# Two-layer network: HGRN mixer, gated convolution, and two grouped mixture-of-experts blocks

A Trainium2 kernel in Tile, and a series of changes to it. Each change is traced through the code, then its result is given.

The kernel keeps 256 tokens in two `[P, NT, D]` tiles and runs `hgrn`, `moe`, `conv` and a second `moe` in turn. Weight blocks arrive by DMA in ring slots, and `Quarters` splits them into high and low float32r parts that the TensorE projections consume four quarters at a time. In `hgrn` Python generators interleave a main chain of projections with a `decay(b)` side generator, which builds score tiles `am` level by level, and with `mix(b)`, which multiplies them with `vv`, applies the gate in `og` and leaves `m[b]` for `out_proj`. PSUM is divided into eight banks: four under "oa", two under "pj" and two under "sc". The order of the code under `tc.manual_schedule()`, tracked tile accesses and the slot counts of each tag order the engines.

## The inputs

The reference program's inputs, by name, type and shape:

~~~text
x: float32 [1, 256, 1024]
hg_w_in: float32 [1, 1024, 5120]
hg_lb_logits: float32 [2, 2, 1024]
hg_norm_w: float32 [1, 128]
hg_w_out: float32 [1, 1024, 1024]
cv_w_in: float32 [1, 1024, 3072]
cv_w: float32 [1, 3, 1024]
cv_w_out: float32 [1, 1024, 1024]
ln_g: float32 [2, 2, 1024]
ln_b: float32 [2, 2, 1024]
moe_w_group: float32 [2, 1024, 4]
moe_b_group: float32 [2, 4]
moe_w_expert: float32 [2, 1024, 32]
moe_b_expert: float32 [2, 32]
moe_w_up: float32 [2, 32, 1024, 1024]
moe_w_down: float32 [2, 32, 512, 1024]
~~~

## The kernel

This version passes the check below. Parts that the changes do not touch are left out, as marked.

~~~python
from collections import deque
from contextlib import ExitStack
import concourse.bass as bass
import concourse.tile as tile
from concourse import mybir
from concourse._compat import with_exitstack
from concourse.masks import make_identity
F32 = mybir.dt.float32
F32R = mybir.dt.float32r
I32 = mybir.dt.int32
U8 = mybir.dt.uint8
AF = mybir.ActivationFunctionType
ALU = mybir.AluOpType
AX = mybir.AxisListType
P = 128
D = 1024
T = 256
NT = 2
KD = 8
H = 8
NE = 32
NG = 4
EG = 8
CAP = 32
ALPHA = 4.0 ** 0.25
LN_EPS = 1e-5
BIG = 1.5e38
FAR = 4096.0
RMS_EPS = 1e-6
MOE0_SLOTS = (2, 2, 2, 2, 1, 1, 4, 4, 4, 1, 1, 1, 3, 1, 3, 1, 1, 1, 3, 3, 3)
R1 = 9
R2 = 4
R3 = 5
R4 = 3
@with_exitstack
def kernel_body(
    ctx: ExitStack,
    tc: tile.TileContext,
    x: bass.AP,
    hg_w_in: bass.AP,
# ... lines 41 to 55 left out
):
    nc = tc.nc
    act, dve, pool, pe = nc.scalar, nc.vector, nc.gpsimd, nc.tensor
    const = ctx.enter_context(tc.tile_pool(name="const", bufs=1))
    pers = ctx.enter_context(tc.tile_pool(name="pers", bufs=1))
    small = ctx.enter_context(tc.tile_pool(name="small", bufs=2))
    ring1 = ctx.enter_context(tc.tile_pool(name="ring1", bufs=R1))
    psum = ctx.enter_context(tc.tile_pool(name="psum", bufs=2, space=bass.MemoryType.PSUM))
    ctx.enter_context(tc.manual_schedule())
    def bank(tag, bufs=2):
        return psum.tile([P, 512], F32, name=tag, tag=tag, bufs=bufs)
    ring = deque([ring1] * R1)
    def load(src, parts=1, between=None, queue=nc.sync):
        w = ring[0].tile([P, 2048], F32, name="w")
        ring.rotate(-1)
        k = src.shape[1]
        n = k // parts
        for i in range(0, k, n):
            queue.dma_start(w.rearrange("p (k c) -> p k c", k=k)[:, i:i + n], src[:, i:i + n])
            if between and not i:
                between()
        return w
    def load_halves(srcs):
        ws = []
        for _ in srcs:
            ws.append(ring[0].tile([P, 2048], F32, name="w"))
            ring.rotate(-1)
        for f in range(2):
            for w, s in zip(ws, srcs):
                for j in range(2):
                    fs = slice(f * 512, f * 512 + 512)
                    nc.sync.dma_start(w.rearrange("p (j c) -> p j c", j=2)[:, j, fs], s[:, j, fs])
        yield ws
    def without(pool_):
        rest = [p for p in ring if p is not pool_]
        ring.clear()
        ring.extend(rest)
    def cols(w, c0):
        return w.rearrange("(k p) c -> p k c", p=P)[:, :, c0:c0 + 256]
    def rows(w, r0):
        return w[r0:r0 + 256].rearrange("(a p) f -> p a f", p=P)
    xa = pers.tile([P, NT, D], F32, name="xa")
    xb = pers.tile([P, NT, D], F32, name="xb")
    def load_x(f):
        for t in range(NT):
            fs = slice(f * 512, f * 512 + 512)
            nc.sync.dma_start(xa[:, t, fs], x[0, t * P:(t + 1) * P, fs])
    ident = const.tile([P, P], F32, name="ident")
    make_identity(nc, ident)
    def keep_warm(n, tag="sc"):
        ps = bank(tag)
        for _ in range(n):
            pe.matmul(ps[:, 0:P], ident, ident, start=True, stop=True)
    keep_warm(9)
    ones = const.tile([P, P], F32, name="ones")
    dve.memset(ones, 1.0)
    before = const.tile([P, P], F32, name="before")
    pool.affine_select(out=before, in_=ones, pattern=[[1, P]], compare_op=ALU.is_gt, fill=0.0,
                       base=0, channel_multiplier=-1)
    slot = const.tile([P, CAP], F32, name="slot")
    pool.iota(slot, pattern=[[1, CAP]], base=0, channel_multiplier=0, allow_small_or_imprecise_dtypes=True)
    rank4 = const.tile([P, NG], F32, name="rank4")
    pool.iota(rank4, pattern=[[-1, NG]], base=NG, channel_multiplier=0, allow_small_or_imprecise_dtypes=True)
    dve.scalar_tensor_tensor(before, ident, FAR, before, ALU.mult, ALU.add)
    far = const.tile([1, NT * NE], F32, name="far")
    dve.memset(far, -FAR)
    top = const.tile([P, NT, 8], F32, name="top")
    dve.memset(top, 2.0 * BIG)
    thr = const.tile([P, 7], F32, name="thr")
    pool.iota(thr, pattern=[[CAP, 7]], base=CAP, channel_multiplier=0, allow_small_or_imprecise_dtypes=True)
    mhalf = const.tile([P, 4], F32, name="mhalf")
    pool.memset(mhalf, -0.5)
    fold = const.tile([P, 36], F32, name="fold")
    dve.tensor_tensor(fold, ident[:, 0:36], ident[:, 64:100], ALU.add)
    warm = const.tile([P, 1], F32, name="warm")
    act.activation(warm, ones[:, 0:1], AF.Tanh)
    load_x(0)
    par = const.tile([P, P], F32, name="par")
# ... lines 134 to 136 left out
    parT = const.tile([P, 64], F32, name="parT")
    lnT = const.tile([P, 96], F32, name="lnT")
    def lng(i):
        return lnT[:, 8 * i:8 * i + 8]
    def lnb(i):
        return lnT[:, 32 + 8 * i:40 + 8 * i]
    lbl = parT[:, 0:32].rearrange("p (l n) -> p l n", l=2)
    convw = lnT[:, 64:88].rearrange("p (j k) -> p j k", j=3)
    nwh = const.tile([P, 1], F32, name="nwh")
    fa = const.tile([P, 16], F32, name="fa")
    fb = const.tile([P, 16], F32, name="fb")
    ka = const.tile([P, 16], F32, name="ka")
    kb = const.tile([P, 16], F32, name="kb")
    def parameters():
# ... lines 151 to 154 left out
        lb4 = const.tile([P, 4, 16], F32, name="lb4")
# ... lines 156 to 167 left out
    wr = const.tile([P, KD, 64], F32, name="wr")
    pool.memset(wr, 0.0)
    br = const.tile([1, 36], F32, name="br")
    cb = const.tile([P, 36], F32, name="cb")
    def load_norms():
        par = const.tile([P, P], F32, name="par")
        nc.sync.dma_start(par[0:32], ln_g.rearrange("l i (k p) -> (l i k) p", p=P))
        nc.sync.dma_start(par[32:64], ln_b.rearrange("l i (k p) -> (l i k) p", p=P))
        nc.sync.dma_start(par[64:88], cv_w[0].rearrange("j (k p) -> (j k) p", p=P))
        return par
    def turn_norms(par):
        pp = bank("sc")
        pe.transpose(pp[:, 0:88], par[0:88], ident[0:88, 0:88])
        act.copy(lnT[:, 0:88], pp[:, 0:88])
    def load_router(l):
        w, b = wr, br
        nc.sync.dma_start(w[:, :, 0:4], moe_w_group[l].rearrange("(k p) g -> p k g", p=P))
        nc.sync.dma_start(w[:, :, 4:36], moe_w_expert[l].rearrange("(k p) g -> p k g", p=P))
        nc.sync.dma_start(b[:, 0:4], moe_b_group[l:l + 1])
        nc.sync.dma_start(b[:, 4:36], moe_b_expert[l:l + 1])
    def router(l, wb):
        w, b = wr, br
        i = 2 * l
        sh = [P, KD, 64]
        wb = wb().rearrange("p (k n) -> p k n", k=KD)
        r = small.tile([P, 64], F32, name="wsum", bufs=1)
        dve.tensor_tensor(wb, w, lnb(i)[:, :, None].to_broadcast(sh), ALU.mult)
        dve.tensor_reduce(r, wb.rearrange("p k n -> p n k"), AX.X, ALU.add)
        yield
        ps = bank("sc")
        pe.matmul(ps[:, 0:36], ones, r[:, 0:36], start=True, stop=False)
        pe.matmul(ps[:, 0:36], ones[0:1, :], b, start=False, stop=True)
        act.copy(cb, ps[:, 0:36])
        dve.tensor_tensor(w, w, lng(i)[:, :, None].to_broadcast(sh), ALU.mult)
        r = small.tile([P, 64], F32, name="wsum", bufs=1)
        dve.tensor_reduce(r, w.rearrange("p k n -> p n k"), AX.X, ALU.add)
        yield
        ps = bank("sc")
        pe.matmul(ps[:, 0:64], ones, r, start=True, stop=True)
        yield
        r = small.tile([P, 64], F32, name="wsum", bufs=1)
        dve.tensor_scalar(r, ps[:, 0:64], -1.0 / D, None, ALU.mult)
        dve.tensor_tensor(w, w, r[:, None, :].to_broadcast(sh), ALU.add)
    def transpose_x(src, evac, together=1):
        for k0 in range(0, KD // 2, together):
            vs = [bank("oa", 4).rearrange("p (k t) -> p k t", k=2) for _ in range(together)]
            for t in range(NT):
                for n, v in enumerate(vs):
                    for a in range(2):
                        k = 2 * (k0 + n) + a
                        pe.transpose(v[:, a, t * P:(t + 1) * P], src[:, t, k * P:(k + 1) * P], ident)
            for n, v in enumerate(vs):
                evac(k0 + n, v)
                yield
    def split(hi, lo, src, eng=None):
        act.activation(hi, src, AF.Copy)
        (eng or dve).tensor_tensor(lo, src, hi.bitcast(F32), ALU.subtract)
    class Quarters:
        def __init__(self, pool_, srcs, last=(0, 1, 2, 3), first=False, ahead=4, between=None, lo_on=(0, 1, 0, 1)):
            self.pool, self.srcs, self.ahead = pool_, iter(srcs), ahead
            self.left, self.last, self.between, self.lo_on = len(srcs), last, between, lo_on
            self.todo, self.done = [], []
            self.first = first
        def emit(self):
# ... lines 232 to 243 left out
            hi = self.pool.tile([P, 512], F32R, name="whi", bufs=5)
            lo = self.pool.tile([P, 512], F32R, name="wlo", bufs=5)
# ... lines 246 to 249 left out
        def take(self):
            while len(self.done) < self.ahead + 1 and (n := len(self.done)) is not None:
                self.emit()
                if len(self.done) == n:
                    break
            return self.done.pop(0)
    def proj_w(ps, xtl, ws):
        xt, xl = xtl
        for q in range(4):
            hi, lo = ws.take()
            hv = hi.rearrange("p (k c) -> p k c", k=2)
            lv = lo.rearrange("p (k c) -> p k c", k=2)
            for m in range(2):
                o = ps[:, m * T:(m + 1) * T]
                cs = slice(m * P, (m + 1) * P)
                for j in range(2):
                    k = 2 * q + j
                    pe.matmul(o, hv[:, j, cs], xt[:, k], start=k == 0 and m == 0, stop=False, skip_group_check=True)
                    pe.matmul(o, hv[:, j, cs], xl[:, k], start=False, stop=False, skip_group_check=True)
                    pe.matmul(o, lv[:, j, cs], xt[:, k], start=False, stop=k == KD - 1, skip_group_check=True)
            yield
    def proj_x(ps, xtl, ws):
        xt, xl = xtl
        for q in range(4):
# ... lines 274 to 284 left out
            yield
    def run(g):
        for _ in g:
            pass
    def chain(*gens):
        for g in gens:
            yield from g
    class Side:
        def __init__(self, gen, n, d, due=0, first=None):
            self.gen, self.n, self.d, self.due, self.first = gen, n, d, due, first or (lambda: None)
        def weave(self, main, after=None):
            for i, _ in enumerate(main):
                self.first()
                self.due += self.n
                while self.due >= self.d:
                    self.due -= self.d
                    next(self.gen, None)
                if after:
                    after(i)
        def finish(self):
            run(self.gen)
    BY_BLOCK = ((0, 0), (0, 1), (1, 0), (1, 1))
    BY_HALF = ((0, 0), (1, 0), (0, 1), (1, 1))
    def out_proj(oa, c, mh, ml, ws):
        for a, f in BY_HALF if c == 3 else BY_BLOCK:
            hv, lv = ws.take()
            for t in range(NT):
                ts = slice(t * P, (t + 1) * P)
                o = oa[t][f]
                pe.matmul(o, mh[:, a, ts], hv, start=c == 0 and a == 0, stop=False)
                pe.matmul(o, mh[:, a, ts], lv, start=False, stop=False)
                pe.matmul(o, ml[:, a, ts], hv, start=False, stop=c == 3 and a == 1)
            yield
    def stat_tiles():
        return small.tile([P, NT, 2, 6], F32, name="st")
    def stats(st):
        mv = small.tile([P, NT, 2], F32, name="mv")
        rs = small.tile([P, NT], F32, name="rs")
        for t in range(NT):
            dve.bn_aggr(mv[:, t], st[:, t])
        pool.tensor_scalar(rs, mv[:, :, 1], LN_EPS, None, ALU.add)
        pool.tensor_tensor(rs, rs, mhalf[:, 0:NT], ALU.pow)
        return mv, rs
    def less_mean(mv, rs):
        nm = small.tile([P, NT], F32, name="nm")
        dve.scalar_tensor_tensor(nm, mv[:, :, 0], -1.0, rs, ALU.mult, ALU.mult)
        return nm
    def row_bcast(v, scale, f, dg):
        dg = dg.rearrange("p (k c) -> p k c", k=4)
        dve.scalar_tensor_tensor(dg, ident[:, None, :].to_broadcast([P, 4, P]), scale,
                                 v[:, 4 * f:4 * f + 4, None].to_broadcast([P, 4, P]), ALU.mult, ALU.mult)
        ps = bank("sc")
        pe.matmul(ps, ones, dg.rearrange("p k c -> p (k c)"), start=True, stop=True)
        return ps
    def finish_mixer(dst, src, oa, out):
        st = stat_tiles()
        for f in range(2):
            next(out)
            next(out)
            fs = slice(f * 512, f * 512 + 512)
            for t in range(NT):
                dve.scalar_tensor_tensor(dst[:, t, fs], src[:, t, fs], ALPHA, oa[t][f], ALU.mult, ALU.add)
            for t in range(NT):
                dve.bn_stats(st[:, t, f], dst[:, t, fs])
        run(out)
        return st
    def pools(left, name, n):
        return [left.enter_context(tc.tile_pool(name=f"{name}{k}", bufs=2, reuse_waits="tile")) for k in range(n)]
    KINDS = (32, 16, 8, 4, 2, 1)
    def hgrn(src, left):
        w_in = hg_w_in[0]
        vam = left.enter_context(tc.tile_pool(name="vam", bufs=1))
        pm, px, pw, pj, pl = pools(left, "hg", 5)
        xtl = [p.tile([P, KD, T], F32R, name=n, bufs=1) for p, n in ((px, "xt"), (pl, "xl"))]
        rec = ExitStack()
        rc = rec.enter_context(tc.tile_pool(name="rec", bufs=2, side="right"))
        def x_evac(k2, v):
            ks = slice(2 * k2, 2 * k2 + 2)
            split(xtl[0][:, ks], xtl[1][:, ks], v)
        def qf(b):
            return [cols(w_in, D * z + 256 * b) for z in range(3)]
        vs = [cols(w_in, 3 * D + 256 * c) for c in range(4)]
        gs = [cols(w_in, 4 * D + 256 * c) for c in range(4)]
        order = qf(0) + vs[0:2] + qf(1) + vs[2:4] + qf(2) + gs[0:1] + qf(3) + gs[1:4]
        order += [rows(hg_w_out[0], 256 * c) for c in range(4)]
        ws = Quarters(pw, order, (0, 2, 1, 3), first=True, ahead=0,
                      between=lambda: load_x(1), lo_on=(0, 0, 0, 0))
        vv = vam.tile([P, NT, D], F32, name="vv")
        kmask = rc.tile([P, len(KINDS), P], U8, name="kmask", bufs=1)
        og = xb
        QK, later = {}, []
        def forget():
            if later:
                k, f, tv, n = later.pop(0)
                act.activation(f, tv, AF.Identity, bias=fb[:, n:n + 1], scale=fa[:, n:n + 1])
                act.activation(k, tv, AF.Identity, bias=kb[:, n:n + 1], scale=ka[:, n:n + 1])
        def project(b):
            ps = bank("pj")
            yield from proj_w(ps, xtl, ws)
            qq = rc.tile([P, 2, 2, T], F32, name="qq")
            kk = rc.tile([P, 2, 2, T], F32, name="kk")
            tt = rc.tile([P, 2, 2, T], F32, name="tt")
            QK[b] = qq, kk, tt
            th = pj.tile([P, 512], F32, name="th")
            act.activation(th, ps, AF.Tanh, scale=0.5)
            q0 = qq[:, 0].rearrange("p h t -> p (h t)")
            dve.scalar_tensor_tensor(q0, th, 1.0, ps, ALU.add, ALU.mult)
            for d in range(2):
                ps = bank("pj")
                yield from proj_w(ps, xtl, ws)
                th = pj.tile([P, 512], F32, name="th")
                act.activation(th, ps, AF.Tanh, scale=0.5)
                for h in range(2):
                    later.append((kk[:, d, h], tt[:, 1 - d, h], th[:, h * T:(h + 1) * T], 8 * d + 2 * b + h))
        ams = {}
        def firsts(kk, h):
            kc = rc.tile([P, 2, T], F32, name="kc")
            kb0 = kk[:, 0, 0, 0:1]
            act.copy(kc.rearrange("p hd (n s r) -> p (hd n) s r", s=2, r=h),
                     bass.AP(tensor=kb0.tensor, offset=kb0.offset,
                             ap=[kb0.ap[0], [2 * h, T // h], [2 * T + h, 2], [1, h]]))
            return kc
        def decay(b):
            qq, kk, tt = QK[b]
            while later:
                forget()
            am = vam.tile([P, 2, NT, T], F32, name="am", bufs=4)
            ams[b] = am
            dst = am.rearrange("p hd j (k i) -> p hd j k i", k=2)
            def diag(rows_, cs):
                base = am[rows_, 0, 0, cs]
                return bass.AP(tensor=base.tensor, offset=base.offset,
                               ap=[base.ap[0], [NT * T, 2], [T + P, NT], list(base.ap[-1])])
            def scores(ps, kv):
                for hd in range(2):
                    for j in range(NT):
                        o = (hd * NT + j) * P
                        js = slice(j * P, (j + 1) * P)
                        yield ps[:, o:o + P], kv[:, hd, js], hd, js
            ks = rc.tile([P, 2, T], F32, name="ks", bufs=1)
            dve.tensor_tensor(ks, kk[:, 0], kk[:, 1], ALU.add)
            ps = bank("oa", 4)
            for o, kx, hd, js in scores(ps, ks):
                pe.matmul(o, kx, qq[:, 0, hd, js], start=True, stop=True)
            act.copy(diag(slice(0, P), slice(0, P)), ps.rearrange("p (hd j i) -> p hd j i", hd=2, j=NT))
            dve.tensor_tensor(qq[:, 1], qq[:, 0], tt[:, 1], ALU.mult)
            dve.tensor_tensor(qq[:, 0], qq[:, 0], tt[:, 0], ALU.mult)
            kc = firsts(kk, 1)
            yield
            tcur = tt
            for h in (1, 2, 4, 8, 16, 32, 64, 128):
                ps = bank("oa", 4)
                v = ps.rearrange("p (hd j i) -> p hd j i", hd=2, j=NT)
                if h == 128:
                    for hd in range(2):
                        for j in range(NT):
                            pe.matmul(v[:, hd, j], kk[:, j, hd, j * P:j * P + P],
                                      qq[:, 1 - j, hd, (1 - j) * P:(1 - j) * P + P], start=True, stop=True)
                    for j in range(NT):
                        act.copy(dst[:, :, j, 1 - j], v[:, :, j])
                    return
                def both(a, hd, o):
                    base = a[:, 0, hd, o:o + 1]
                    return bass.AP(tensor=base.tensor, offset=base.offset,
                                   ap=[base.ap[0], [2 * h, (P if hd is not None else 4 * P) // (2 * h)],
                                       [2 * T + h, 2], [1, h]])
                for o, kx, hd, js in scores(ps, kc):
                    pe.matmul(o, kx, both(qq, hd, js.start), start=True, stop=True)
                nb = T // (2 * h)
                def diagonal(a):
                    base = a[:, 0, 0, 0:1]
                    return bass.AP(tensor=base.tensor, offset=base.offset,
                                   ap=[base.ap[0], [2 * T + h, 2], [2 * h, 2 * nb], [1, h]])
                def factors(d):
                    base = tcur[:, 0, 0, 0:1]
                    o, step = (1, 4 * nb - 1) if d else (4 * nb + 1, -4 * nb - 1)
                    return bass.AP(tensor=base.tensor, offset=base.offset + o,
                                   ap=[base.ap[0], [step, 2], [2, 2 * nb], [0, h]])
                dve.tensor_tensor(diagonal(kk), diagonal(kk), factors(0), ALU.mult)
                if h < 64:
                    kc = firsts(kk, 2 * h)
                dve.tensor_tensor(diagonal(qq), diagonal(qq), factors(1), ALU.mult)
                if h < 64:
                    tn = rc.tile([P, 2, 2, nb], F32, name=f"tt{2 * h}", bufs=1)
# ... lines 469 to 471 left out
                if h == 64:
                    for s in range(2):
                        r = slice(s * 64, s * 64 + 64)
                        act.copy(diag(r, slice(64 - s * 64, P - s * 64)), v[r, :, :, 64 - s * 64:P - s * 64])
                else:
                    dve.copy_predicated(diag(slice(0, P), slice(0, P)),
                                        kmask[:, KINDS.index(h), None, None, :].to_broadcast([P, 2, NT, P]), v)
                yield
        def values(c):
            ps = bank("pj")
            yield from proj_x(ps, xtl, ws)
            act.copy(vv[:, :, 256 * c:256 * c + 256], ps.rearrange("p (t f) -> p t f", t=NT))
        def mix(b):
            am = ams[b]
            ps = bank("sc")
            v = ps.rearrange("p (t hd f) -> p t hd f", t=NT, hd=2)
            for t in range(NT):
                for hd in range(2):
                    cs = slice((2 * b + hd) * P, (2 * b + hd + 1) * P)
                    for j in range(NT):
                        pe.matmul(v[:, t, hd], am[:, hd, j, t * P:(t + 1) * P], vv[:, j, cs],
                                  start=j == 0, stop=j == NT - 1)
            sq = pj.tile([P, NT, 2, P], F32, name="sq", tag="th")
            act.activation(sq, v, AF.Square)
            yield
            ss = small.tile([P, NT, 2], F32, name="ss")
            dve.tensor_reduce(ss, sq, AX.X, ALU.add)
            pool.tensor_scalar(ss, ss, 1.0 / P, RMS_EPS, ALU.mult, ALU.add)
            pool.tensor_tensor(ss, ss, mhalf.rearrange("p (t hd) -> p t hd", t=NT), ALU.pow)
            yield
            yield
            for t in range(NT):
                for hd in range(2):
                    o = og[:, t, (2 * b + hd) * P:(2 * b + hd + 1) * P]
                    dve.scalar_tensor_tensor(o, v[:, t, hd], ss[:, t, hd:hd + 1], o, ALU.mult, ALU.mult)
            yield
            yield
            gate_turn(b)
            yield
        def masks():
            jj = rc.tile([P, P], I32, name="jj", tag="ks", bufs=1)
            ii = rc.tile([P, P], I32, name="ii", tag="kc")
            ub = rc.tile([P, P], U8, name="ub", tag="tt2", bufs=1)
            pool.iota(jj, pattern=[[0, P]], base=0, channel_multiplier=1)
            pool.iota(ii, pattern=[[1, P]], base=0, channel_multiplier=0)
            dve.tensor_tensor(jj, jj, ii, ALU.bitwise_xor)
            yield
            dve.tensor_copy(ub, jj)
            for n, h in enumerate(KINDS):
                dve.tensor_scalar(kmask[:, n], ub, h, None, ALU.bitwise_and)
                yield
        m = {}
        def gated(c):
            ps = bank("pj")
            yield from proj_x(ps, xtl, ws)
            th = pj.tile([P, 512], F32, name="th")
            act.activation(th, ps, AF.Tanh, scale=0.5)
            dve.scalar_tensor_tensor(og[:, :, 256 * c:256 * c + 256], th.rearrange("p (t f) -> p t f", t=NT), 1.0,
                                     ps.rearrange("p (t f) -> p t f", t=NT), ALU.add, ALU.mult)
        def gate_turn(c):
            ps = bank("sc")
            v = ps.rearrange("p (a t) -> p a t", a=2)
            for a in range(2):
                k = 2 * c + a
                for t in range(NT):
                    pe.transpose(v[:, a, t * P:(t + 1) * P], og[:, t, k * P:(k + 1) * P], ident)
            mh = pm.tile([P, 2, T], F32R, name="mh", bufs=3)
            ml = pm.tile([P, 2, T], F32R, name="ml", bufs=3)
            act.activation(mh, v, AF.Copy, scale=nwh)
            dve.scalar_tensor_tensor(ml, v, nwh, mh.bitcast(F32), ALU.mult, ALU.subtract)
            m[c] = mh, ml
        first = project(0)
        turns = transpose_x(src, x_evac)
        kinds = masks()
        next(turns)
        ws.emit()
        for _ in range(3):
            next(turns)
            next(first)
            ws.emit()
        ws.ahead = 4
        for n, _ in enumerate(first, 3):
            if n == 3:
                parameters()
            elif n:
                next(kinds, None)
        mixes = [mix(b) for b in range(4)]
        def go_on(*turns):
            return lambda i: [next(mixes[b], None) for b, first in turns if i >= first]
        def stage(b, quarters, main, after=None):
            side = Side(decay(b), 9, quarters, 0, forget)
            side.weave(main, after)
            side.finish()
        stage(0, 20, chain(values(0), values(1), project(1)))
        norms = load_norms()
        load_router(0)
        stage(1, 20, chain(values(2), values(3), project(2)))
        turn_norms(norms)
        stage(2, 16, chain(gated(0), project(3)), go_on((0, 6)))
        routes = router(0, lambda: pj.tile([P, 512], F32, name="th"))
        stage(3, 12, chain(gated(1), gated(2), gated(3)), go_on((1, 4), (2, 9)))
        rec.close()
        oa = [[bank("oa", 4) for f in range(2)] for t in range(NT)]
        for c in range(3):
            for _ in out_proj(oa, c, *m[c], ws):
                next(mixes[2], None)
                next(mixes[3], None)
                if c:
                    next(routes, None)
        run(routes)
        return finish_mixer(xb, src, oa, out_proj(oa, 3, *m[3], ws))
    def conv(xs, dst, left, y, st):
        w_in = cv_w_in[0]
        cm, cx, cw, cv, cl = pools(left, "cv", 5)
        xtl = [p.tile([P, KD, T], F32R, name=n, bufs=1) for p, n in ((cx, "xt"), (cl, "xl"))]
        nc.scalar.dma_start(dst[:, 0], ln_g[0, 1:2].to_broadcast([P, D]))
        nc.scalar.dma_start(dst[:, 1], ln_b[0, 1:2].to_broadcast([P, D]))
        def x_evac(k2, v):
            xf = cv.tile([P, 2, T], F32, name="xf", tag="cg")
            for a in range(2):
                k = 2 * k2 + a
                act.activation(xf[:, a], v[:, a], AF.Identity, bias=lnb(1)[:, k:k + 1], scale=lng(1)[:, k:k + 1])
            hi, lo = (z[:, 2 * k2:2 * k2 + 2] for z in xtl)
            dve.tensor_copy(hi, xf)
            dve.tensor_tensor(lo, xf, hi.bitcast(F32), ALU.subtract)
        order = []
        for c in range(4):
            z = [cols(w_in, D * n + 256 * c) for n in (1, 2, 0)]
            if c:
                z.insert(3 if c == 3 else 1, rows(cv_w_out[0], 256 * (c - 1)))
            order += z
        ws = Quarters(cw, order + [rows(cv_w_out[0], 768)], (0, 2, 1, 3), first=True)
        mv, rs = stats(st)
        for _ in range(2):
# ... lines 606 to 610 left out
        for k2, _ in enumerate(transpose_x(xs, x_evac)):
            if k2 % 2:
                ws.emit()
        oa = [[bank("oa", 4) for f in range(2)] for t in range(NT)]
        m = {}
        for c in range(4):
            pc = bank("pj")
            run(proj_w(pc, xtl, ws))
            cg = cv.tile([P, 512], F32, name="cg")
            act.copy(cg, pc)
            if c in (1, 2):
                run(out_proj(oa, c - 1, *m[c - 1], ws))
            ph = bank("pj")
            run(proj_w(ph, xtl, ws))
            u = cm.tile([P, 2, T + 2], F32, name="u")
            pool.memset(u[:, :, 0:1], 0.0)
# ... lines 627 to 629 left out
            y = cv.tile([P, 2, T], F32, name="y", bufs=1)
            for a in range(2):
                k = 2 * c + a
                act.activation(y[:, a], u[:, a, 0:T], AF.Copy, scale=convw[:, 0, k:k + 1])
                for j in (1, 2):
                    dve.scalar_tensor_tensor(y[:, a], u[:, a, j:j + T], convw[:, j, k:k + 1], y[:, a],
                                             ALU.mult, ALU.add)
            pb = bank("pj")
            run(proj_w(pb, xtl, ws))
            dve.tensor_tensor(y, y, pb.rearrange("p (a t) -> p a t", a=2), ALU.mult)
            mh = cm.tile([P, 2, T], F32R, name="mh")
            ml = cm.tile([P, 2, T], F32R, name="ml")
            split(mh, ml, y)
            m[c] = mh, ml
            if c < 2:
                pool.tensor_tensor(xs[:, c], xs[:, c], dst[:, 0], ALU.mult)
                pool.tensor_tensor(xs[:, c], xs[:, c], dst[:, 1], ALU.add)
        run(out_proj(oa, 2, *m[2], ws))
        return finish_mixer(dst, xs, oa, out_proj(oa, 3, *m[3], ws))
    def moe(l, xs, acc, left, st, order=None):
        i = 2 * l
        mo = left.enter_context(tc.tile_pool(name="mo", bufs=1, reuse_waits="tile"))
        r3 = left.enter_context(tc.tile_pool(name="ring3", bufs=R3, reuse_waits="tile"))
        if order:
            ring.clear()
            ring.extend(r3 if n == 3 else rings[n] for n in order)
        else:
            ring.extend([r3] * R3)
        yt = [mo.tile([P, 2, T], F32, name="yt", tag=g) for g in ("mth", "hT")]
        y4 = mo.tile([P, 4, T], F32, name="y4", tag="xy")
        yt += [y4[:, 0:2], y4[:, 2:4]]
        def y_evac(k2, v):
            act.copy(yt[k2], v)
        pz = bank("pj")
        def logits(k):
            r = slice(64 * (k % 2), 64 * (k % 2) + 64)
            pe.matmul(pz[r, 0:T], wr[:, k], yt[k // 2][:, k % 2], start=k < 2, stop=k >= KD - 2,
                      tile_position=(0, 64 * (k % 2)))
        mv, rs = stats(st)
        run(transpose_x(xs, y_evac, 2))
        for k in range(KD):
            logits(k)
        zc = mo.tile([P, T], F32, name="zc", tag="ogt")
        act.copy(zc, pz[:, 0:T])
        pl = bank("sc")
        lgp = pl[:, 0:72].rearrange("p (t n) -> p t n", t=NT)
        lg = mo.tile([P, NT, 36], F32, name="lg")
        for t in range(NT):
            pe.matmul(lgp[:, t], zc[:, t * P:(t + 1) * P], fold, start=True, stop=True)
        keep_warm(12, "pj")
        for t in range(NT):
            dve.scalar_tensor_tensor(lg[:, t], lgp[:, t], rs[:, t:t + 1], cb, ALU.mult, ALU.add)
# ... lines 682 to 685 left out
        sc = mo.tile([P, NT, 8], F32, name="sc_")
        goh = mo.tile([P, NT, NG], F32, name="goh")
        ge = mo.tile([P, NT, NG], F32, name="ge")
        le = mo.tile([P, NT, NG, EG], F32, name="le")
        m8 = mo.tile([P, NT, 8], F32, name="m8")
        sel = mo.tile([P, NT, NE], F32, name="sel_")
        gate = mo.tile([P, NT, NE], F32, name="gate")
        pos = mo.tile([P, NT, NE], F32, name="pos")
        lev = le.rearrange("p t g e -> p t (g e)")
        def col(n, w=None):
            c = sc[:, :, n:n + 1]
            return c if w is None else c.to_broadcast([P, NT, w])
        dve.tensor_reduce(col(0), gl, AX.X, ALU.max)
        for t in range(NT):
# ... lines 700 to 731 left out
        cx = mo.tile([P, 9 + 112], F32, name="cx")
        rounds = mo.tile([P, 1], I32, name="rounds")
        def count():
            pc = bank("sc")
            for t in range(NT):
                pe.matmul(pc[:, 0:NE], ones, sel[:, t], start=t == 0, stop=t == 1)
            dve.tensor_reduce(cx[:, 8:9], pc[:, 0:NE], AX.X, ALU.max)
            dve.tensor_scalar(cx[:, 0:7], thr, cx[:, 8:9], None, ALU.is_lt)
            dve.tensor_reduce(cx[:, 7:8], cx[:, 0:7], AX.X, ALU.add)
            dve.tensor_copy(rounds, cx[:, 7:8])
        def base():
            for f in range(2):
                fs = slice(f * 512, f * 512 + 512)
                dg = mo.tile([P, 512], F32, name="mth")
                g = row_bcast(lng(i), ALPHA, f, dg)
                for t in range(NT):
                    dve.tensor_tensor(acc[:, t, fs], xs[:, t, fs], g, ALU.mult)
                dg = mo.tile([P, 512], F32, name="mth")
                b = row_bcast(lnb(i), ALPHA, f, dg)
                for t in range(NT):
                    dve.tensor_tensor(acc[:, t, fs], acc[:, t, fs], b, ALU.add)
        def srcs(g):
            return [w[l, 4 * g + j:4 * g + j + 2, P * k:P * k + P].rearrange("j p f -> p j f")
                    for w, n in ((moe_w_up, 8), (moe_w_down, 4)) for k in range(n) for j in (0, 2)]
        def group(g, ws, *between, ranks=pos, last=False):
            es = slice(4 * g, 4 * g + 4)
            sh = [P, NT, 4, CAP]
            oh = mo.tile(sh, F32, name="oh")
# ... lines 760 to 764 left out
            xg = mo.tile([P, KD, P], F32, name="xg", tag="xy")
            pu = [bank("pj"), bank("pj")]
            def gather(kp):
                ps = bank("sc")
                v = ps[:, 0:256].rearrange("p (k s) -> p k s", k=2)
                for a in range(2):
                    k = 2 * kp + a
                    for t in range(NT):
                        pe.matmul(v[:, a], xs[:, t, k * P:(k + 1) * P], ohv[:, t], start=t == 0, stop=t == 1)
                for a in range(2):
                    k = 2 * kp + a
                    act.activation(xg[:, k], v[:, a], AF.Identity, bias=lnb(i)[:, k:k + 1], scale=lng(i)[:, k:k + 1])
            def experts(o, x, wv, f, first, last):
                for j in range(4):
                    r = slice(32 * j, 32 * j + 32)
                    pe.matmul(o[f][r], x[:, r], wv[j // 2][:, 1024 * (j % 2) + 512 * f:][:, 0:512],
                              start=first, stop=last, tile_position=(0, 32 * j))
            def up(kp):
                for k in range(2 * kp, 2 * kp + 2):
                    wv = next(ws), next(ws)
                    for f in range(2):
                        experts(pu, xg[:, k], wv, f, k == 0, k == KD - 1)
# ... lines 787 to 798 left out
            ogt = mo.tile([P, T], F32, name="ogt")
            act.copy(ogt, ps[:, 0:T])
            y = [[None, None], [None, None]]
            def take_up(f, tag):
                for t in range(NT):
                    y[t][f] = bank(tag, 4 if tag == "oa" else 2)
                    pe.matmul(y[t][f], ident, acc[:, t, f * 512:f * 512 + 512], start=True, stop=False)
# ... lines 806 to 808 left out
            th = mo.tile([P, 512], F32, name="mth")
# ... lines 810 to 815 left out
            hT = mo.tile([P, 4, P], F32, name="hT")
            act.copy(hT, ps.rearrange("p (n s) -> p n s", n=4))
            py = [bank("oa", 4), bank("oa", 4)]
            def down(wv, n, f):
                experts(py, hT[:, n], wv, f, n == 0, n == 3)
            yy = mo.tile([P, D], F32, name="yy", tag="xy")
            evac = (act.copy, dve.tensor_copy)
            if not last:
                for n in range(4):
                    wv = next(ws), next(ws)
                    for f in range(2):
                        down(wv, n, f)
                for f in range(2):
                    evac[f](yy[:, f * 512:f * 512 + 512], py[f])
                for f in range(2):
                    for t in range(NT):
                        fs = slice(f * 512, f * 512 + 512)
                        ps = bank("oa", 4)
                        pe.matmul(ps, ogt[:, t * P:(t + 1) * P], yy[:, fs], start=True, stop=True)
                        dve.tensor_tensor(acc[:, t, fs], acc[:, t, fs], ps, ALU.add)
                return None
            take_up(1, "pj")
            for n in range(2):
                wv = next(ws), next(ws)
                for f in range(2):
                    down(wv, n, f)
            wv = next(ws)
            st = stat_tiles()
            for f in range(2):
                fs = slice(f * 512, f * 512 + 512)
                for n in range(2, 4):
                    down(wv[2 * n - 4:2 * n - 2], n, f)
                    if f == 1 and l == 1:
                        keep_warm(2 * (n - 1))
                act.copy(yy[:, fs], py[f])
# ... lines 851 to 856 left out
        def stream(ss, queue=nc.sync):
            for s in ss:
                yield load(s, queue=queue)
        group(0, stream(srcs(0)), gates, base, count, ranks=prv)
        if l == 0:
# ... lines 862 to 864 left out
        s3 = srcs(3)
        without(r3)
        ahead = [load(s) for s in s3[:len(ring)]]
        rest_ = list(ring)
        n = nc.values_load(rounds[0:1, 0:1], min_val=0, max_val=7)
        ring.clear()
        ring.extend([r3] * R3)
        with tc.If(n > 0), tc.For_i(0, n):
            dve.tensor_scalar(pos, pos, -float(CAP), None, ALU.add)
            for g in range(8):
                group(g, stream(srcs(g), nc.gpsimd))
        ring.extend(rest_)
        dve.scalar_tensor_tensor(pos, cx[:, 7:8].to_broadcast([P, NT * NE]).rearrange("p (t e) -> p t e", t=NT),
                                 float(CAP), pos, ALU.mult, ALU.add)
        def rest():
            yield from ahead
            yield from stream(s3[len(ahead):])
        def last_gb():
            for n, v in enumerate((lng(3), lnb(3))):
                for f in range(2):
                    dg = mo.tile([P, 512], F32, name="mth")
                    act.copy(xs[:, n, f * 512:f * 512 + 512], row_bcast(v, 1.0, f, dg))
        for g in range(3, 8):
            extra = []
            if l == 0 and g == 3:
                extra = [lambda: run(router(1, lambda: mo.tile([P, 512], F32, name="mth")))]
            if l == 1 and g == 7:
                extra = [last_gb]
            s = srcs(g)
            if g == 7:
                without(r3)
            ws = rest() if g == 3 else stream(s) if g < 7 else chain(stream(s[:20]), load_halves(s[20:]))
            y = group(g, ws, *extra, last=g == 7)
        return y
    with ExitStack() as left:
        st = hgrn(xa, left)
    rings = {1: ring1,
             2: ctx.enter_context(tc.tile_pool(name="ring2", bufs=R2, side="right", reuse_waits="tile")),
             4: ctx.enter_context(tc.tile_pool(name="ring4", bufs=R4, reuse_waits="tile"))}
    with ExitStack() as left:
        y, st = moe(0, xb, xa, left, st, MOE0_SLOTS)
    with ExitStack() as left:
        st = conv(xa, xb, left, y, st)
    with ExitStack() as left:
        y, st = moe(1, xb, xa, left, st)
        mv, rs = stats(st)
        nm = less_mean(mv, rs)
# ... lines 912 to 922 left out
_INS = ['x', 'hg_w_in', 'hg_lb_logits', 'hg_norm_w', 'hg_w_out', 'cv_w_in', 'cv_w', 'cv_w_out', 'ln_g', 'ln_b',
        'moe_w_group', 'moe_b_group', 'moe_w_expert', 'moe_b_expert', 'moe_w_up', 'moe_w_down']
_OUTS = [((1, 256, 1024), 'float32')]
def kernel(**inputs):
    import numpy as _np
    import concourse.bacc as _bacc
    from concourse.bass_utils import run_bass_kernel_spmd as _run
    nc = _bacc.Bacc("TRN2", target_bir_lowering=False, num_devices=1)
    arrays, args = {}, []
    for name in _INS:
        a = _np.ascontiguousarray(inputs[name])
        arrays[f"in_{name}_dram"] = a
        args.append(nc.dram_tensor(f"in_{name}_dram", a.shape, mybir.dt.from_np(a.dtype), kind="ExternalInput").ap())
    for i, (shape, dtype) in enumerate(_OUTS):
        args.append(nc.dram_tensor(f"out_{i}_dram", shape, mybir.dt.from_np(_np.dtype(dtype)),
                                   kind="ExternalOutput").ap())
    with tile.TileContext(nc) as tc:
        kernel_body(tc, *args)
# ... lines 941 to 943 left out
~~~

## The check

Each version is built for the chip and then run in the instruction-level simulator with its race detector on. The run must end, and the outputs must be finite and agree with the reference within bounds. A version can fail by a data race (a PSUM bank conflict among them), a semaphore race, a deadlock, NaN or inf, wrong values, a read of memory that it has not written, or a refusal by the build. The simulator fills memory that was never written with NaN and refuses most reads of bytes that still belong to an earlier tile. Tile gives a tile its slot at its first write; tiles of one tag take their slots in the order in which the code first writes them, while other ready work may be reordered; a deadlock over slots is found when the kernel is built.

## Change 1, to the kernel above

~~~diff
--- before.py
+++ after.py
@@ -397,6 +397,7 @@
                 for h in range(2):
                     later.append((kk[:, d, h], tt[:, 1 - d, h], th[:, h * T:(h + 1) * T], 8 * d + 2 * b + h))
         ams = {}
+        level_banks = ["oa", 4]
         def firsts(kk, h):
             kc = rc.tile([P, 2, T], F32, name="kc")
             kb0 = kk[:, 0, 0, 0:1]
@@ -408,7 +409,7 @@
             qq, kk, tt = QK[b]
             while later:
                 forget()
-            am = vam.tile([P, 2, NT, T], F32, name="am", bufs=4)
+            am = vam.tile([P, 2, NT, T], F32, name="am", bufs=2)
             ams[b] = am
             dst = am.rearrange("p hd j (k i) -> p hd j k i", k=2)
             def diag(rows_, cs):
~~~

The change cuts the `am` tiles in `vam` from four slots to two and adds a list `level_banks` that nothing reads. Two things are to be checked: whether `mix(0)` has issued its reads of `ams[0]` before `decay(2)` first writes its `am`, and whether `mix(1)` has issued its reads of `ams[1]` before `decay(3)` first writes its own.

`stage(2, 16, ...)` adds nine per step against sixteen, so `decay(2)` advances at steps 1, 3, 5 and onward. Its first advance writes its `am` in `act.copy(diag(slice(0, P), slice(0, P)), ...)`. `go_on((0, 6))` starts `mix(0)`, whose matmuls read `ams[0]`, at step 6. The third `am` is therefore written in code ahead of the reads that release the first. Stage 3 repeats the fault: `decay(3)` writes at step 1 and `mix(1)` starts at step 4. The stage 2 pair is met first.

Both slots hold `ams[0]` and `ams[1]`, so the copy on ScalarE waits for the matmuls of `mix(0)`. Under `tc.manual_schedule()` those follow the `h` = 1 score matmuls of step 3 on TensorE, which read `kc`. `kc = firsts(kk, 1)` is an `act.copy` that follows the waiting copy. The Trainium skill's page "PSUM — Partial Sum Buffer" gives ScalarE a strict FIFO queue and matmuls that start in program order. Copy, `kc`, scores and `mix(0)` wait in a circle, and neither slot is freed.

Verdict: it deadlocks.

Result: the version deadlocked.

~~~text
DeadlockException: Deadlock detected!
Tile w_2293 (needed by I-2294, InstDMACopy from kernel.py::74) is waiting for a slot of tag 'w' (without tag= or offset=, a tile's tag is its name) of pool 'ring1' (bufs=9); all of that tag's slots are held by w_1372, w_1471, w_1583, w_1689, w_1790, w_1901, w_2026, w_2152, w_2226.
Tile am_1410 (needed by I-1418, InstTensorCopy from kernel.py::430) is waiting for a slot of tag 'am' (without tag= or offset=, a tile's tag is its name) of pool 'vam' (bufs=2); all of that tag's slots are held by am_503, am_967.
If the tiles on a line above must be live at the same time, raise bufs= for their tag or give some of them another tag.
  line 940, in kernel: with tile.TileContext(nc) as tc:
~~~

## Change 2, to the kernel above

~~~diff
--- before.py
+++ after.py
@@ -27,7 +27,7 @@
 BIG = 1.5e38
 FAR = 4096.0
 RMS_EPS = 1e-6
-MOE0_SLOTS = (2, 2, 2, 2, 1, 1, 4, 4, 4, 1, 1, 1, 3, 1, 3, 1, 1, 1, 3, 3, 3)
+MOE0_SLOTS = (4, 1, 1, 1, 2, 1, 1, 3, 3, 1, 1, 2, 2, 2, 1, 4, 4, 1, 3, 3, 3)
 R1 = 9
 R2 = 4
 R3 = 5
@@ -354,10 +354,12 @@
     def hgrn(src, left):
         w_in = hg_w_in[0]
         vam = left.enter_context(tc.tile_pool(name="vam", bufs=1))
-        pm, px, pw, pj, pl = pools(left, "hg", 5)
+        vvp = left.enter_context(tc.tile_pool(name="vvp", bufs=1))
+        pm, px, pl, pw, pj = pools(left, "hg", 5)
         xtl = [p.tile([P, KD, T], F32R, name=n, bufs=1) for p, n in ((px, "xt"), (pl, "xl"))]
         rec = ExitStack()
         rc = rec.enter_context(tc.tile_pool(name="rec", bufs=2, side="right"))
+        rqk = [rec.enter_context(tc.tile_pool(name=f"rec{n}", bufs=1, side="right")) for n in (1, 0)][::-1]
         def x_evac(k2, v):
             ks = slice(2 * k2, 2 * k2 + 2)
             split(xtl[0][:, ks], xtl[1][:, ks], v)
@@ -365,11 +367,13 @@
             return [cols(w_in, D * z + 256 * b) for z in range(3)]
         vs = [cols(w_in, 3 * D + 256 * c) for c in range(4)]
         gs = [cols(w_in, 4 * D + 256 * c) for c in range(4)]
-        order = qf(0) + vs[0:2] + qf(1) + vs[2:4] + qf(2) + gs[0:1] + qf(3) + gs[1:4]
+        order = qf(0)
+        for b in range(4):
+            order += vs[b:b + 1] + gs[b:b + 1] + (qf(b + 1) if b < 3 else [])
         order += [rows(hg_w_out[0], 256 * c) for c in range(4)]
         ws = Quarters(pw, order, (0, 2, 1, 3), first=True, ahead=0,
                       between=lambda: load_x(1), lo_on=(0, 0, 0, 0))
-        vv = vam.tile([P, NT, D], F32, name="vv")
+        vv = vvp.tile([P, NT, D], F32, name="vv")
         kmask = rc.tile([P, len(KINDS), P], U8, name="kmask", bufs=1)
         og = xb
         QK, later = {}, []
@@ -381,9 +385,9 @@
         def project(b):
             ps = bank("pj")
             yield from proj_w(ps, xtl, ws)
-            qq = rc.tile([P, 2, 2, T], F32, name="qq")
-            kk = rc.tile([P, 2, 2, T], F32, name="kk")
-            tt = rc.tile([P, 2, 2, T], F32, name="tt")
+            qq = rqk[b % 2].tile([P, 2, 2, T], F32, name="qq")
+            kk = rqk[b % 2].tile([P, 2, 2, T], F32, name="kk")
+            tt = rqk[b % 2].tile([P, 2, 2, T], F32, name="tt")
             QK[b] = qq, kk, tt
             th = pj.tile([P, 512], F32, name="th")
             act.activation(th, ps, AF.Tanh, scale=0.5)
@@ -397,6 +401,7 @@
                 for h in range(2):
                     later.append((kk[:, d, h], tt[:, 1 - d, h], th[:, h * T:(h + 1) * T], 8 * d + 2 * b + h))
         ams = {}
+        level_banks = ["oa", 4]
         def firsts(kk, h):
             kc = rc.tile([P, 2, T], F32, name="kc")
             kb0 = kk[:, 0, 0, 0:1]
@@ -423,7 +428,7 @@
                         yield ps[:, o:o + P], kv[:, hd, js], hd, js
             ks = rc.tile([P, 2, T], F32, name="ks", bufs=1)
             dve.tensor_tensor(ks, kk[:, 0], kk[:, 1], ALU.add)
-            ps = bank("oa", 4)
+            ps = bank(*level_banks)
             for o, kx, hd, js in scores(ps, ks):
                 pe.matmul(o, kx, qq[:, 0, hd, js], start=True, stop=True)
             act.copy(diag(slice(0, P), slice(0, P)), ps.rearrange("p (hd j i) -> p hd j i", hd=2, j=NT))
@@ -433,7 +438,7 @@
             yield
             tcur = tt
             for h in (1, 2, 4, 8, 16, 32, 64, 128):
-                ps = bank("oa", 4)
+                ps = bank(*level_banks)
                 v = ps.rearrange("p (hd j i) -> p hd j i", hd=2, j=NT)
                 if h == 128:
                     for hd in range(2):
@@ -562,22 +567,25 @@
             side = Side(decay(b), 9, quarters, 0, forget)
             side.weave(main, after)
             side.finish()
-        stage(0, 20, chain(values(0), values(1), project(1)))
+        oa = []
+        def out(c):
+            if not oa:
+                level_banks[:] = "pj", 2
+                oa.extend([bank("oa", 4) for f in range(2)] for t in range(NT))
+            yield from out_proj(oa, c, *m[c], ws)
+        stage(0, 20, chain(values(0), gated(0), project(1)))
         norms = load_norms()
         load_router(0)
-        stage(1, 20, chain(values(2), values(3), project(2)))
+        stage(1, 20, chain(values(1), gated(1), project(2)), go_on((0, 2)))
         turn_norms(norms)
-        stage(2, 16, chain(gated(0), project(3)), go_on((0, 6)))
+        stage(2, 20, chain(values(2), gated(2), project(3)), go_on((1, 2)))
         routes = router(0, lambda: pj.tile([P, 512], F32, name="th"))
-        stage(3, 12, chain(gated(1), gated(2), gated(3)), go_on((1, 4), (2, 9)))
+        stage(3, 16, chain(values(3), gated(3), out(0), out(1)), go_on((2, 2)))
         rec.close()
-        oa = [[bank("oa", 4) for f in range(2)] for t in range(NT)]
-        for c in range(3):
-            for _ in out_proj(oa, c, *m[c], ws):
-                next(mixes[2], None)
-                next(mixes[3], None)
-                if c:
-                    next(routes, None)
+        for _ in out(2):
+            next(mixes[3], None)
+            next(routes, None)
+        run(mixes[3])
         run(routes)
         return finish_mixer(xb, src, oa, out_proj(oa, 3, *m[3], ws))
     def conv(xs, dst, left, y, st):
~~~

The change pairs each value block with its gate block, starts `out_proj` inside the last stage, and gives `vv`, `qq`, `kk` and `tt` pools of their own. Two things are to be checked: whether `decay(3)` and `out` together always find free banks under "oa" and "pj", and whether each `gate_turn(c)` has set `m[c]` before `out(c)` reads it.

In stage 3 the side adds nine per step against sixteen, so `decay(3)` advances at steps 1, 3, 5, 7, 8, 10, 12, 14 and 15. The first four advances take "oa" banks, and each empties its bank in the same advance by `act.copy` or `dve.copy_predicated`. After eight steps of `values(3)` and `gated(3)`, `out(0)` starts at step 8. It sets `level_banks[:] = "pj", 2` before it claims four "oa" banks. The five levels from `h` = 8 to 128 then use "pj". There `gated(3)` has already issued its last reads, and each level empties its own bank, so two suffice.

`gate_turn(b)` runs on the sixth advance of `mix(b)`. With a start at step 2, it sets `m[0]`, `m[1]` and `m[2]` at step 7 of stages 1, 2 and 3. `out` is a generator, so `*m[c]` is read when it begins: step 8 for `c` = 0, step 12 for 1, and after the stage for 2. `run(mixes[3])` sets `m[3]` ahead of the last `out_proj`. The new `order` lists `vs[b]`, `gs[b]`, `qf(b + 1)` exactly as the stages call them.

Verdict: it passes the check.

Result: the version passed the check.

## Change 3, on top of change 2

~~~diff
--- before.py
+++ after.py
@@ -27,11 +27,8 @@
 BIG = 1.5e38
 FAR = 4096.0
 RMS_EPS = 1e-6
-MOE0_SLOTS = (4, 1, 1, 1, 2, 1, 1, 3, 3, 1, 1, 2, 2, 2, 1, 4, 4, 1, 3, 3, 3)
-R1 = 9
-R2 = 4
-R3 = 5
-R4 = 3
+MOE0_SLOTS = "a4 a5 a6 a7 d0 a8 a9 a0 c0 c1 a1 a2 d1 d2 d3 b0 b1 a3 c2 c3 c4"
+SLOTS = {"a": 10, "b": 2, "c": 5, "d": 4}
 @with_exitstack
 def kernel_body(
     ctx: ExitStack,
@@ -59,12 +56,17 @@
     const = ctx.enter_context(tc.tile_pool(name="const", bufs=1))
     pers = ctx.enter_context(tc.tile_pool(name="pers", bufs=1))
     small = ctx.enter_context(tc.tile_pool(name="small", bufs=2))
-    ring1 = ctx.enter_context(tc.tile_pool(name="ring1", bufs=R1))
+    def ring_slots(stack, kind, **kw):
+        names = [f"{kind}{n}" for n in range(SLOTS[kind])]
+        up = kw.get("side") != "right"
+        return {n: stack.enter_context(tc.tile_pool(name=n, bufs=1, reuse_waits="tile", **kw))
+                for n in (names if up else names[::-1])}
+    slots = ring_slots(ctx, "a")
     psum = ctx.enter_context(tc.tile_pool(name="psum", bufs=2, space=bass.MemoryType.PSUM))
     ctx.enter_context(tc.manual_schedule())
     def bank(tag, bufs=2):
         return psum.tile([P, 512], F32, name=tag, tag=tag, bufs=bufs)
-    ring = deque([ring1] * R1)
+    ring = deque(slots.values())
     def load(src, parts=1, between=None, queue=nc.sync):
         w = ring[0].tile([P, 2048], F32, name="w")
         ring.rotate(-1)
@@ -86,8 +88,8 @@
                     fs = slice(f * 512, f * 512 + 512)
                     nc.sync.dma_start(w.rearrange("p (j c) -> p j c", j=2)[:, j, fs], s[:, j, fs])
         yield ws
-    def without(pool_):
-        rest = [p for p in ring if p is not pool_]
+    def without(some):
+        rest = [p for p in ring if p not in some]
         ring.clear()
         ring.extend(rest)
     def cols(w, c0):
@@ -353,8 +355,8 @@
     KINDS = (32, 16, 8, 4, 2, 1)
     def hgrn(src, left):
         w_in = hg_w_in[0]
-        vam = left.enter_context(tc.tile_pool(name="vam", bufs=1))
-        vvp = left.enter_context(tc.tile_pool(name="vvp", bufs=1))
+        vam = left.enter_context(tc.tile_pool(name="vam", bufs=1, reuse_waits="tile"))
+        vvp = left.enter_context(tc.tile_pool(name="vvp", bufs=1, reuse_waits="tile"))
         pm, px, pl, pw, pj = pools(left, "hg", 5)
         xtl = [p.tile([P, KD, T], F32R, name=n, bufs=1) for p, n in ((px, "xt"), (pl, "xl"))]
         rec = ExitStack()
@@ -413,7 +415,7 @@
             qq, kk, tt = QK[b]
             while later:
                 forget()
-            am = vam.tile([P, 2, NT, T], F32, name="am", bufs=4)
+            am = vam.tile([P, 2, NT, T], F32, name="am", bufs=2)
             ams[b] = am
             dst = am.rearrange("p hd j (k i) -> p hd j k i", k=2)
             def diag(rows_, cs):
@@ -657,12 +659,13 @@
     def moe(l, xs, acc, left, st, order=None):
         i = 2 * l
         mo = left.enter_context(tc.tile_pool(name="mo", bufs=1, reuse_waits="tile"))
-        r3 = left.enter_context(tc.tile_pool(name="ring3", bufs=R3, reuse_waits="tile"))
+        here = ring_slots(left, "c")
+        r3 = list(here.values())
         if order:
             ring.clear()
-            ring.extend(r3 if n == 3 else rings[n] for n in order)
+            ring.extend({**slots, **here}[n] for n in order.split())
         else:
-            ring.extend([r3] * R3)
+            ring.extend(r3)
         yt = [mo.tile([P, 2, T], F32, name="yt", tag=g) for g in ("mth", "hT")]
         y4 = mo.tile([P, 4, T], F32, name="y4", tag="xy")
         yt += [y4[:, 0:2], y4[:, 2:4]]
@@ -876,7 +879,7 @@
         rest_ = list(ring)
         n = nc.values_load(rounds[0:1, 0:1], min_val=0, max_val=7)
         ring.clear()
-        ring.extend([r3] * R3)
+        ring.extend(r3)
         with tc.If(n > 0), tc.For_i(0, n):
             dve.tensor_scalar(pos, pos, -float(CAP), None, ALU.add)
             for g in range(8):
@@ -906,9 +909,8 @@
         return y
     with ExitStack() as left:
         st = hgrn(xa, left)
-    rings = {1: ring1,
-             2: ctx.enter_context(tc.tile_pool(name="ring2", bufs=R2, side="right", reuse_waits="tile")),
-             4: ctx.enter_context(tc.tile_pool(name="ring4", bufs=R4, reuse_waits="tile"))}
+    slots.update(ring_slots(ctx, "d", side="right"))
+    slots.update(ring_slots(ctx, "b"))
     with ExitStack() as left:
         y, st = moe(0, xb, xa, left, st, MOE0_SLOTS)
     with ExitStack() as left:
~~~

The change replaces the multi-buffer ring pools with named single-slot pools, rewrites `MOE0_SLOTS` in those names, and gives `am` two slots. Two things are to be checked: whether `mix(b)` has issued its last read of `ams[b]` before `decay(b + 2)` first writes its `am`, and whether `ring` holds only slots of open pools at every `load`.

`mix(b)` reads `ams[b]` only in its first advance, in the matmuls into `v`. `go_on((0, 2))` makes that advance at step 2 of stage 1 and `go_on((1, 2))` at step 2 of stage 2. `decay(2)` first writes its `am` in stage 2 and `decay(3)` in stage 3. Each read is thus issued in the stage before the write that needs its slot. `decay(4)` does not exist, so `ams[2]` and `ams[3]` keep the two slots, and two are enough.

In `hgrn` the ring holds ten "a" pools, opened on `ctx`. `slots.update` adds four "d" and two "b" pools on `ctx` before `moe(0, ...)`, and `here` opens five "c" pools on `left`. `MOE0_SLOTS` names these 21 once each. The loop's ring holds only `r3`, still open, and `ring.extend(rest_)` restores the others. At `g == 7` `without(r3)` runs before the lazy `stream` and `load_halves` load anything, so no "c" pool remains when `left` closes. `conv` then sees 16 pools of `ctx`, and the second `moe` appends its own five and drops them likewise.

Verdict: it passes the check.

Result: the version passed the check.

## Change 4, on top of change 3

~~~diff
--- before.py
+++ after.py
@@ -360,8 +360,9 @@
         pm, px, pl, pw, pj = pools(left, "hg", 5)
         xtl = [p.tile([P, KD, T], F32R, name=n, bufs=1) for p, n in ((px, "xt"), (pl, "xl"))]
         rec = ExitStack()
-        rc = rec.enter_context(tc.tile_pool(name="rec", bufs=2, side="right"))
-        rqk = [rec.enter_context(tc.tile_pool(name=f"rec{n}", bufs=1, side="right")) for n in (1, 0)][::-1]
+        rc = rec.enter_context(tc.tile_pool(name="rec", bufs=2, side="right", reuse_waits="tile"))
+        rqk = [rec.enter_context(tc.tile_pool(name=f"rec{n}", bufs=1, side="right", reuse_waits="tile"))
+               for n in (1, 0)][::-1]
         def x_evac(k2, v):
             ks = slice(2 * k2, 2 * k2 + 2)
             split(xtl[0][:, ks], xtl[1][:, ks], v)
@@ -430,7 +431,7 @@
                         yield ps[:, o:o + P], kv[:, hd, js], hd, js
             ks = rc.tile([P, 2, T], F32, name="ks", bufs=1)
             dve.tensor_tensor(ks, kk[:, 0], kk[:, 1], ALU.add)
-            ps = bank(*level_banks)
+            ps = bank("oa", 4)
             for o, kx, hd, js in scores(ps, ks):
                 pe.matmul(o, kx, qq[:, 0, hd, js], start=True, stop=True)
             act.copy(diag(slice(0, P), slice(0, P)), ps.rearrange("p (hd j i) -> p hd j i", hd=2, j=NT))
@@ -440,7 +441,7 @@
             yield
             tcur = tt
             for h in (1, 2, 4, 8, 16, 32, 64, 128):
-                ps = bank(*level_banks)
+                ps = bank("oa", 4)
                 v = ps.rearrange("p (hd j i) -> p hd j i", hd=2, j=NT)
                 if h == 128:
                     for hd in range(2):
~~~

The change adds `reuse_waits="tile"` to the `rec` pools and makes `decay` draw its banks from "oa" throughout instead of from `level_banks`. Two things are to be checked: whether tiles placed where the `rec` pools lay wait for the last accesses to the old tiles, and whether `decay(3)` can still obtain "oa" banks once `out` has taken four for its sums.

`side.finish()` in `stage(3, ...)` exhausts `decay(3)`, and `rec.close()` stands after that call. All accesses to `qq`, `kk`, `tt`, `kc`, `ks` and `kmask` thus precede in code the tiles of `ring_slots(ctx, "d", side="right")`. The build records each tile's accessors and generates the waits between users of the same bytes, so that place holds.

`decay(3)` advances at steps 1, 3, 5, 7, 8, 10 and on. At step 8 the first quarter of `out(0)` first writes `oa[0][0]` and `oa[1][0]`. The `h` = 8 level still finds an "oa" bank and empties it. At step 9 the second quarter first writes `oa[0][1]` and `oa[1][1]`, which fills all four slots. At step 10 the `h` = 16 level calls `bank("oa", 4)` for a fifth. The sums are released only when `finish_mixer` reads them, after quarters of `out_proj(oa, 3, *m[3], ws)` that use `m[3]`. `m[3]` comes from `mix(3)`, whose matmuls read `ams[3]`, and that tile still lacks the `h` = 16 scores. The level waits for banks whose release waits for the level.

Verdict: it deadlocks.

Result: the version deadlocked.

~~~text
DeadlockException: Deadlock detected!
Tile oa_2192 (needed by I-2193, InstMatmult from kernel.py::460) is waiting for a slot of tag 'oa' (without tag= or offset=, a tile's tag is its name) of pool 'psum' (bufs=4); all of that tag's slots are held by oa_2144, oa_2145, oa_2146, oa_2147.
Tile whi_2216 (needed by I-2218, InstActivation from kernel.py::225) is waiting for a slot of tag 'whi' (without tag= or offset=, a tile's tag is its name) of pool 'hg3' (bufs=5); all of that tag's slots are held by whi_2104, whi_2150, whi_2172, whi_2182, whi_2204.
Tile w_2641 (needed by I-2642, InstDMACopy from kernel.py::76) is waiting for a slot of tag 'w' (without tag= or offset=, a tile's tag is its name) of pool 'a1' (bufs=1); all of that tag's slots are held by w_2148.
[cut]
~~~

## Change 5, to the kernel above

~~~diff
--- before.py
+++ after.py
@@ -556,8 +556,7 @@
             elif n:
                 next(kinds, None)
         mixes = [mix(b) for b in range(4)]
-        def go_on(*turns):
-            return lambda i: [next(mixes[b], None) for b, first in turns if i >= first]
+        later_mixes = chain(*mixes[:3])
         def stage(b, quarters, main, after=None):
             side = Side(decay(b), 9, quarters, 0, forget)
             side.weave(main, after)
@@ -567,17 +566,18 @@
         load_router(0)
         stage(1, 20, chain(values(2), values(3), project(2)))
         turn_norms(norms)
-        stage(2, 16, chain(gated(0), project(3)), go_on((0, 6)))
+        stage(2, 16, chain(gated(0), project(3)), lambda i: i >= 6 and next(later_mixes, None))
         routes = router(0, lambda: pj.tile([P, 512], F32, name="th"))
-        stage(3, 12, chain(gated(1), gated(2), gated(3)), go_on((1, 4), (2, 9)))
+        stage(3, 12, chain(gated(1), gated(2), gated(3)), lambda i: i >= 4 and next(later_mixes, None))
         rec.close()
         oa = [[bank("oa", 4) for f in range(2)] for t in range(NT)]
         for c in range(3):
             for _ in out_proj(oa, c, *m[c], ws):
-                next(mixes[2], None)
+                next(later_mixes, None)
                 next(mixes[3], None)
                 if c:
                     next(routes, None)
+        run(mixes[3])
         run(routes)
         return finish_mixer(xb, src, oa, out_proj(oa, 3, *m[3], ws))
     def conv(xs, dst, left, y, st):
~~~

The change advances the first three `mix` generators one after another through a single chain, in place of separate starting steps, and runs `mixes[3]` to its end after the loop. Two things are to be checked: whether `gated(b)` has written its columns of `og` before `mix(b)` multiplies them, and whether `m[c]` is set before `out_proj` is called for that `c`.

`mix` yields six times, and its fourth advance runs `dve.scalar_tensor_tensor(o, v[:, t, hd], ss[:, t, hd:hd + 1], o, ALU.mult, ALU.mult)`, which reads `og`. Stage 2 has sixteen steps, four from `gated(0)` and twelve from `project(3)`, and from step 6 each advances `later_mixes`. Steps 6 to 11 use up the six yields of `mix(0)`. Step 12 passes into `mix(1)`, and step 15 is its fourth advance. It reads columns 256 to 511 of `og`, which is `xb`. `gated(1)`, the first writer of those columns, is called only in stage 3, and `gated(0)` has filled columns 0 to 255 alone. The multiplication reads parts of `xb` that nothing has written.

`m[0]` is set at step 11 of stage 2, and `m[1]` and `m[2]` at steps 5 and 11 of stage 3. `m[3]` is set within the twelve steps of the `out_proj` loop, so that place holds. On a chip the result would also be wrong, because `gated(1)` overwrites the product before `gate_turn(1)` transposes it.

Verdict: it reads memory that it has not written, or goes out of bounds.

Result: the version read memory that it had not written, or went out of bounds.

~~~text
RuntimeError: Attempt to read data for sbuf tensor xb_73 (id: 7) accessed memory that's uninitialized
~~~
